# A change to a kernel

A Trainium2 kernel in raw Bass. Each change is traced through the code before it is run; then its result is given, and at the end why.

## The inputs

From the reference program:

~~~python
D_MODEL = 1024
BATCH = 1
SEQ = 256
DEPTH = 2
DEC_BATCH = 8
DEC_SEQ = 4
PAST_LEN = 2048
PAGE_SIZE = 128
D_MIX = D_MODEL
D_A = D_MIX // 4
D_B = D_MIX // 4
D_C = D_MIX // 4
D_D = D_MIX - D_A - D_B - D_C
CONV_A_W = 31
CONV_C_W = 3
CHUNK = 128
N_HEADS_B = 4
HD_B = D_B // N_HEADS_B
POOL_WINDOWS = (2, 4, 8, 16)
N_POOL_GROUPS = 4
POOL_GC = D_D // N_POOL_GROUPS
POOL_PAST = 15
D_IN = 2 * D_A + 2 * D_B + 3 * D_C + D_D
SPLIT_POINTS = (D_A, 2 * D_A, 2 * D_A + D_B, 2 * D_A + 2 * D_B, 2 * D_A + 2 * D_B + D_C,
                2 * D_A + 2 * D_B + 2 * D_C, 2 * D_A + 2 * D_B + 3 * D_C)
D_FF = (7 * D_MODEL) // 2
N_EXPERTS = 8
TOP_K = 2
MOE_BLOCK = 128
N_DENSE = (DEPTH + 1) // 2
N_MOE = DEPTH // 2
ALPHA = (2.0 * DEPTH) ** 0.25
BETA = (8.0 * DEPTH) ** -0.25
LN_EPS = 1e-5
kernel_name = "hymba_conv_gmlp_pool_deepnorm_decode"
~~~

The reference program's inputs, by name, type and shape:

~~~text
x_prompt: float32 [1, 256, 1024]
x_sample: float32 [8, 4, 1024]
state_conv_a: float32 [2, 8, 30, 256]
state_conv_c: float32 [2, 8, 2, 256]
state_pool_d: float32 [2, 8, 15, 256]
ln_in_g: float32 [1024]
ln_in_b: float32 [1024]
w_in: float32 [2, 1024, 2048]
conv_a_w: float32 [2, 31, 256]
conv_a_b: float32 [2, 256]
ln_a_g: float32 [2, 256]
ln_a_b: float32 [2, 256]
ln_v_g: float32 [2, 256]
ln_v_b: float32 [2, 256]
w_s: float32 [2, 4, 128, 128]
b_s: float32 [2, 4, 128]
conv_c_w: float32 [2, 3, 256]
w_pool: float32 [2, 4, 64, 64]
pool_scale: float32 [2, 256]
w_out: float32 [2, 1024, 1024]
ln_mix_g: float32 [2, 1024]
ln_mix_b: float32 [2, 1024]
w_ff_gate: float32 [1, 1024, 3584]
w_ff_up: float32 [1, 1024, 3584]
w_ff_down: float32 [1, 3584, 1024]
w_router: float32 [1, 1024, 8]
w_e_gate: float32 [1, 8, 1024, 3584]
w_e_up: float32 [1, 8, 1024, 3584]
w_e_down: float32 [1, 8, 3584, 1024]
ln_ffn_g: float32 [2, 1024]
ln_ffn_b: float32 [2, 1024]
~~~

## The kernel

This version passes the check below. Parts that the changes do not touch are left out, as marked.

~~~python
from contextlib import ExitStack
import numpy as np
import concourse.bass as bass
from concourse import mybir
ALU = mybir.AluOpType
ACT = mybir.ActivationFunctionType
AX_X = mybir.AxisListType.X
F32 = mybir.dt.float32
F32R = mybir.dt.float32r
I32 = mybir.dt.int32
P = 128
DEPTH, D_MODEL, SEQ, DEC_BATCH, DEC_SEQ = 2, 1024, 256, 8, 4
N_SAMPLE = DEC_BATCH * DEC_SEQ
TOKENS = SEQ + N_SAMPLE
KB = D_MODEL // P
MB = 2
# ... lines 17 to 19 left out
D_FF, N_EXPERTS = 3584, 8
# ... lines 21 to 23 left out
TT = 3
# ... lines 25 to 36 left out
MAX_EXTRA = 2 * TOKENS // (W + 1)
# ... lines 38 to 47 left out
VEC_ALL = 2 * KB + DEPTH * VEC_LAYER
# ... lines 49 to 51 left out
CST_ALL = sum(n for _, n in CST)
# ... lines 53 to 59 left out
def vec_at(name, layer=None):
# ... lines 61 to 75 left out
def build(nc, t_in, t_out):
    ctx = ExitStack()
    with ctx:
# ... lines 79 to 98 left out
        vec = sb("vec", [P, VEC_ALL])
        cst = sb("cst", [P, CST_ALL])
# ... lines 101 to 104 left out
        ws_s = sb("ws_s", [N_SAMPLE, DEPTH, HEADS, N_SAMPLE])
        bs = sb("bs", [P, DEPTH, MB, TOKENS])
        w_pool = sb("w_pool", [P, DEPTH, MB, P])
# ... lines 108 to 113 left out
        bank = [ctx.enter_context(nc.psum_tensor(f"bank{i}", [P, 512], F32)) for i in range(8)]
# ... lines 115 to 133 left out
        v_tok, at = part(work, at, TT, MB * P)
        assert at <= FB * TOKENS
        dd = sig
# ... lines 137 to 168 left out
        def const(name, dims=None):
            a, n = cst_at(name)
            v = cst[:, a:a + n]
            return v.rearrange("p (a b) -> p a b", a=dims) if dims else v
        ident = const("ident")
        before = const("before")
        ring_in = [sem(f"ring_in{i}") for i in range(SLOTS)]
        x_in, vec_in, cst_in, par_in = sem("x_in"), sem("vec_in"), sem("cst_in"), sem("par_in")
        past_a, past_c, past_d = sem("past_a"), sem("past_c"), sem("past_d")
        ones_ready, setup = sem("ones_ready"), sem("setup")
# ... lines 179 to 182 left out
        z_ready, z_act, z_dve = sem("z_ready"), sem("z_act"), sem("z_dve")
        conv_a, conv_c, gated_c = sem("conv_a"), sem("conv_c"), sem("gated_c")
        v_turned, v_tok_dve, v_tok_act = sem("v_turned"), sem("v_tok_dve"), sem("v_tok_act")
        mixed_b, b_sum, y_b = sem("mixed_b"), sem("b_sum"), sem("y_b")
        pool_step, mapped_d, y_d = sem("pool_step"), sem("mapped_d"), sem("y_d")
# ... lines 188 to 221 left out
        for layer in range(DEPTH):
            for j, c in enumerate(Z_CHUNKS):
                stream.append((in_chunk(t_in["w_in"][layer], c), z_ready, 16 * layer + FPC * (j + 1)))
            for j in range(KB // FPC):
                stream.append((in_chunk(t_in["w_out"][layer], j), proj_ready, KB * proj_uses + FPC * (j + 1)))
            proj_uses += 1
            if layer == 0:
                for g in range(GROUPS):
                    stream.append((in_chunk(t_in["w_ff_gate"][0], g), gate_ready, FPC * (g + 1)))
                    stream.append((in_chunk(t_in["w_ff_up"][0], g), up_ready, FPC * (g + 1)))
                for g in range(GROUPS):
                    done = (down_chunk, FPC * (g + 1)) if g < GROUPS - 1 else (proj_ready, 8 * proj_uses + 8)
                    stream.append((down_rows(t_in["w_ff_down"][0], g), *done))
# ... lines 235 to 248 left out
            c = START + p
            eng.wait_ge(ring_in[c % SLOTS], i * (16 * CPI // SLOTS) + 16 * (c // SLOTS + 1))
        def slot_of(c):
            return ring[c % SLOTS][:, :].rearrange("p (k n) -> p k n", n=FPC * P)
        def down_of(c):
            return ring[c % SLOTS][:, :].rearrange("p (k n) -> p k n", n=D_MODEL)
        def before_split(p):
            return [(kind, g) for g in range(E_GROUPS) for kind, at in (
                ("silu", item_place["up", g, 1] + 2),
                ("act", item_place["up", g, 1] + 3),
                ("parts", item_place["gate", g + 1, 1] + 3 if g + 1 < E_GROUPS else CPI),
            ) if min(at, CPI) == p]
        CUT_AHEAD = 2
        def in_cuts(stage):
            return KB * ["in", "y0", "mix0", "ffn0", "y1"].index(stage)
        Y_ORDER = [6, 7, 4, 5, 2, 3, 0, 1]
        block = ctx.enter_context(nc.Block())
        @block.sync
        def _(sp):
# ... lines 268 to 273 stand in the diff
                slot = down_of(c) if src.shape[2] == D_MODEL else slot_of(c)
                sp.dma_start(slot, src).then_inc(ring_in[c % SLOTS], 16)
            names = {"gate": "w_e_gate", "up": "w_e_up", "down": "w_e_down"}
            def load_item(i, expert):
                for p, (kind, g, half) in enumerate(item_chunks):
                    c = START + p
                    sp.wait_ge(lo_done, i * CPI + (c - SLOTS + 1))
                    w = t_in[names[kind]][0]
                    if kind == "down":
                        rows = GC // 2
                        at = g * GC + half * rows
                        src = w[bass.ds(expert, 1), at:at + rows, :]
                        slot = down_of(c)
                    else:
                        rows = D_MODEL // 2
                        src = w[bass.ds(expert, 1), half * rows:(half + 1) * rows, g * GC:(g + 1) * GC]
                        slot = ring[c % SLOTS][:, :].rearrange("p (k n) -> p k n", n=GC)
                    src = src.rearrange("e (k p) n -> p (e k) n", p=P)
                    sp.dma_start(slot, src).then_inc(ring_in[c % SLOTS], 16)
            with sp.Fori(0, N_EXPERTS) as i:
                load_item(i, i)
            sp.wait_ge(table_ready, 1)
            n_items = sp.value_load(table[0:1, 0:1], min_val=N_EXPERTS, max_val=N_EXPERTS + MAX_EXTRA)
            with sp.If(n_items > N_EXPERTS):
                with sp.Fori(N_EXPERTS, n_items) as i:
                    expert = sp.value_load(table[0:1, bass.ds(i - (N_EXPERTS - 1), 1)],
                                           min_val=0, max_val=N_EXPERTS - 1)
                    load_item(i, expert)
            y_out = t_out["y_t"].rearrange("(k p) t -> p k t", p=P)
            for half in range(2):
                sp.wait_ge(ln_out, LN_AT["ffn1"] + 4 * (half + 1))
                sp.dma_start(y_out[:, 4 * half:4 * half + 4, :], h[:, 4 * half:4 * half + 4, :]).then_inc(st_y, 16)
            sp.wait_ge(st_y, 32)
        @block.tensor
        def _(pe):
            mm = nc.tensor.matmul
            def ln_sums(name, x, sq, weights, ready):
                n, nb = LNS.index(name), LN_BLOCKS[name]
                for b in range(nb):
                    ready(b)
                    last = mm(bank[6][:, 0:TOKENS], weights[:, :], x[:, b, :], start=(b == 0), stop=(b == nb - 1))
                last.then_inc(ln_mean, 1)
                yield
                for b in range(nb):
                    pe.wait_ge(ln_sq, LN_AT[name] + b + 1)
                    last = mm(bank[7][:, 0:TOKENS], weights[:, :], sq[:, b, :], start=(b == 0), stop=(b == nb - 1))
# ... lines 320 to 325 stand in the diff
                              ident[0:rows, 0:rows], start=True, stop=True)
                last.then_inc(ln_spread, 1)
                yield
            def large_ln(name, ready):
                for _ in ln_sums(name, r if name != "in" else h, sq_l, ones_model, ready):
                    pass
            def w_parts(out, c, at, hi, lo, first, last):
                w1, w2 = w_hi[c % SPLIT][:, at:at + P], w_lo[c % SPLIT][:, at:at + P]
                for n, (w, x) in enumerate(((w1, hi), (w1, lo), (w2, hi))):
                    ins = mm(out, w, x, start=(first and n == 0), stop=(last and n == 2), skip_group_check=True)
                return ins
            def z_block(layer, n, c0):
                if n % FPC == 0:
                    pe.wait_ge(lo_done, c0 + n // FPC + 1)
                if n >= 6:
                    if n - 6 in Z_BY_ACT:
                        pe.wait_ge(z_act, len(Z_BY_ACT) * layer + Z_BY_ACT.index(n - 6) + 1)
                    else:
# ... lines 344 to 348 left out
                    last = w_parts(bank[n % 6][:, 0:TOKENS], c0 + n // FPC, k * FPC * P + at, x_hi[:, k, :],
                                   x_lo[:, k, :], k == 0, k == KB - 1)
                last.then_inc(z_ready, 1)
            def mixer(layer, c0):
                name_v, name_a = f"v{layer}", f"a{layer}"
                ln_v = ln_sums(name_v, gv, sq_s, ones_mix,
                               lambda b: pe.wait_ge(z_act, 10 * layer + 3 + b))
                ln_a = ln_sums(name_a, acc_a, sq_s, ones_mix,
                               lambda b: (pe.wait_ge(conv_a, MB * TAPS_A * (layer + 1)),
                                          pe.wait_ge(summed_s, 2 * MB * (layer + 1))))
                for n in range(8):
                    z_block(layer, n, c0)
                next(ln_v)
                for n in range(8, 11):
                    z_block(layer, n, c0)
                next(ln_v)
                for n in range(11, 13):
                    z_block(layer, n, c0)
# ... lines 367 to 377 stand in the diff
                        last = nc.tensor.transpose(bank[6][:, t * 256 + b * P:t * 256 + (b + 1) * P],
                                                   vn[:, b, t * P:(t + 1) * P], ident)
                last.then_inc(v_turned, 1)
# ... lines 381 to 386 stand in the diff
                for b in range(MB):
                    for half in range(2):
                        head, lo = 2 * b + half, 64 * half
                        for t in range(2):
                            mm(bank[b][lo:lo + 64, t * P:(t + 1) * P], v_tok[:, t, head * 64:head * 64 + 64],
                               ws_t[:, layer, head, :], start=True, stop=True)
# ... lines 393 to 398 stand in the diff
                for d in range(KB):
                    if d % FPC == 0:
                        pe.wait_ge(lo_done, c1 + d // FPC + 1)
                    for j, k in enumerate(Y_ORDER):
                        if d == 0:
                            pe.wait_ge(in_lo_done, in_cuts(f"y{layer}") + j + 1)
                        if d == 0 and j == 0:
                            pe.wait_ge(ln_xn, LN_AT[name_a] + MB)
                        last = w_parts(bank[(6 + d) % 8][:, 0:TOKENS], c1 + d // FPC, k * FPC * P + d % FPC * P,
                                       x_hi[:, k, :], x_lo[:, k, :], j == 0, j == KB - 1)
                    last.then_inc(proj_ready, 1)
                return c1 + KB // FPC
            def dense(c0):
                for g in range(GROUPS):
                    for which, ready in ((0, gate_ready), (1, up_ready)):
                        c = c0 + 2 * g + which
                        pe.wait_ge(lo_done, c + 1)
                        for f in range(FPC * g, FPC * (g + 1)):
# ... lines 417 to 422 left out
                                               k * FPC * P + f % FPC * P, x_hi[:, k, :], x_lo[:, k, :],
                                               k == 0, k == KB - 1)
                            last.then_inc(ready, 1)
                c0 += 2 * GROUPS
                pe.wait_ge(act_done, FB)
                for f in range(FB):
                    c = c0 + f // FPC
                    if f % FPC == 0:
                        pe.wait_ge(lo_done, c + 1)
                    pe.wait_ge(act_lo_done, f + 1)
                    at = f % 2 * TOKENS
                    for d in range(KB):
                        last = w_parts(bank[(6 + d) % 8][:, 0:TOKENS], c, f % FPC * D_MODEL + d * P,
                                       ad_hi[:, at:at + TOKENS], ad_lo[:, at:at + TOKENS], f == 0, f == FB - 1)
                        if f == FB - 1:
                            last.then_inc(proj_ready, 1)
                    if f < FB - 1:
                        last.then_inc(down_chunk, 1)
# ... lines 441 to 451 stand in the diff
            large_ln("ffn0", lambda b: pe.wait_ge(r_ready, KB + b + 1))
            c = mixer(1, c)
            large_ln("mix1", lambda b: pe.wait_ge(r_ready, 2 * KB + b + 1))
            pe.wait_ge(ln_out, LN_AT["mix1"] + KB)
            for t in range(TT):
                rows = TILE_ROWS[t]
                for k in range(KB):
                    last = mm(bank[0][0:rows, t * 8:t * 8 + 8], h[:, k, t * P:t * P + rows], w_router[:, k, :],
                              start=(k == 0), stop=(k == KB - 1))
            last.then_inc(logits_ready, 1)
            for t in range(TT):
                rows = TILE_ROWS[t]
                for half in range(2):
                    for k in range(4):
                        last = nc.tensor.transpose(bank[2 + 2 * t + half][0:rows, k * P:(k + 1) * P],
                                                   h[:, 4 * half + k, t * P:t * P + rows], ident)
                    last.then_inc(h_turned, 1)
            pe.wait_ge(chosen_ready, 1)
            for t in range(TT):
                for s in range(t + 1):
                    mm(bank[1][:, t * 8:t * 8 + 8], (before if s == t else ones)[:, :], chosen[:, s, :],
                       start=(s == 0), stop=(s == t))
            for s in range(TT):
                last = mm(bank[1][:, 24:32], ones[:, :], chosen[:, s, :], start=(s == 0), stop=(s == TT - 1))
            last.then_inc(pos_ready, 1)
            def gather(n):
                pe.wait_ge(sel_ready, n + 1)
                for k in range(KB):
                    for t in range(TT):
                        rows = TILE_ROWS[t]
                        last = mm(bank[2 + k // 4][:, k % 4 * W:(k % 4 + 1) * W],
# ... lines 483 to 486 left out
            def parts(out, hi, lo, w_at, columns, first, last):
                slot = w_at % SPLIT
                for n, (x, w) in enumerate(((hi, w_hi), (hi, w_lo), (lo, w_hi))):
                    ins = mm(out, x, w[slot][:, columns], start=(first and n == 0), stop=(last and n == 2),
# ... lines 491 to 497 left out
            n_items = pe.value_load(table[0:1, 0:1], min_val=N_EXPERTS, max_val=N_EXPERTS + MAX_EXTRA)
            with pe.Fori(0, n_items) as i:
# ... lines 500 to 550 left out
                for d in range(KB):
# ... lines 552 to 557 left out
                    mm(bank[[2, 3, 6, 7][d % 4]][:, 0:TOKENS], y_tok[:, d * P:(d + 1) * P], scat[:, :],
                       start=True, stop=True).then_inc(scattered, 1)
            pe.wait_ge(added, n_items * KB + KB)
            large_ln("ffn1", lambda b: None)
        @block.scalar
        def _(act):
            A = nc.scalar.activation
            def v_at(name, layer, b):
                a = vec_at(name, layer) + b
                return vec[:, a:a + 1]
            def ln_squares(name, x, sq):
                for b in range(LN_BLOCKS[name]):
                    act.wait_ge(ln_xc, LN_AT[name] + b + 1)
                    A(sq[:, b, :], x[:, b, :], ACT.Square).then_inc(ln_sq, 1)
            def ln_gain(name, x, out, g, bias, func=ACT.Identity):
                for b in range(LN_BLOCKS[name]):
                    act.wait_ge(ln_xn, LN_AT[name] + b + 1)
                    A(out[:, b, :], x[:, b, :], func, scale=vec[:, g + b:g + b + 1],
                      bias=vec[:, bias + b:bias + b + 1]).then_inc(ln_out, 1)
            def z_out(layer, n, func, *outs):
                act.wait_ge(z_ready, 16 * layer + n + 1)
                b = bank[n % 6]
                if len(outs) == 1:
                    last = A(outs[0], b[:, 0:TOKENS], func)
                else:
                    A(outs[0], b[:, 0:SEQ], func)
                    last = A(outs[1], sample_cols(b), func)
                last.then_inc(z_act, 1)
            def cut(c):
# ... lines 587 to 592 left out
                A(w_hi[c % SPLIT][:, :], ring[c % SLOTS][:, :], ACT.Copy).then_inc(hi_done, 1)
            def cut_rows(x, ks):
                for k in ks:
                    A(x_hi[:, k, :], x[:, k, :], ACT.Copy).then_inc(in_hi_done, 1)
            def mixer(layer, c0):
                for b in range(MB):
                    z_out(layer, b, ACT.Sigmoid, sig[:, b, :])
                cut(c0 + 3)
                cut(c0 + 4)
                for b in range(MB):
                    z_out(layer, 4 + b, ACT.Gelu, gv[:, b, :])
                cut(c0 + 5)
                for b in range(MB):
                    z_out(layer, 6 + b, ACT.Gelu, gu[:, b, :])
                cut(c0 + 6)
                if layer:
                    act.wait_ge(pool_step, 8)
                    act.wait_ge(st_d, 64)
                for b in range(MB):
                    z_out(layer, 8 + b, ACT.Copy, prompt_of(ext_d, b, POOL_PAST),
                          samples_of(ext_d, b, POOL_PAST, POOL_PAST, POOL_PAST + DEC_SEQ))
                cut(c0 + 7)
                ln_squares(f"v{layer}", gv, sq_s)
                for b in range(MB):
                    z_out(layer, 10 + b, ACT.Copy, cc[:, b, :])
                cut(c0 + 8)
# ... lines 619 to 631 stand in the diff
                act.wait_ge(z_dve, len(Z_BY_DVE) * (layer + 1))
                cut_rows(y, [4, 5])
                act.wait_ge(y_b, 2 * (layer + 1))
                cut_rows(y, [2, 3])
                ln_gain(f"a{layer}", acc_a, y, vec_at("ln_a_g", layer), vec_at("ln_a_b", layer), ACT.Silu)
                act.wait_ge(ln_out, LN_AT[f"a{layer}"] + MB)
                cut_rows(y, [0, 1])
                for c in range(c0 + 11, c0 + 15):
                    if c < START + CUT_AHEAD:
                        cut(c)
            def large_ln(name, g, bias, cut_after=False):
                x = h if name == "in" else r
                ln_squares(name, x, sq_l)
                if name == "in":
                    cut(0)
                    cut(1)
                for b in range(KB):
                    act.wait_ge(ln_xn, LN_AT[name] + b + 1)
                    A(h[:, b, :], x[:, b, :], ACT.Identity, scale=vec[:, g + b:g + b + 1],
                      bias=vec[:, bias + b:bias + b + 1]).then_inc(ln_out, 1)
# ... lines 652 to 657 left out
            act.wait_ge(vec_in, 16)
# ... lines 659 to 662 left out
            for g in range(GROUPS):
                for f in range(FPC * g, FPC * (g + 1)):
# ... lines 665 to 667 left out
                    A(gate_d[:, f % 2, :], bank[2 * (f % 3)][:, 0:TOKENS], ACT.Silu).then_inc(silu_done, 1)
                cut(DENSE_AT + 2 * g + 3)
                cut(DENSE_AT + 2 * g + 4)
            for g in range(GROUPS):
                for f in range(FPC * g, FPC * (g + 1)):
# ... lines 673 to 675 left out
                    A(ad_hi[:, f % 2 * TOKENS:(f % 2 + 1) * TOKENS], act_d[:, f, :], ACT.Copy).then_inc(act_hi_done, 1)
# ... lines 677 to 683 left out
            for t in range(TT):
                rows = TILE_ROWS[t]
                act.wait_ge(h_turned, 2 * t + 2)
                A(h_tok[0:rows, t, 512:1024], bank[3 + 2 * t][0:rows, :], ACT.Copy).then_inc(h_tok_act, 1)
            act.wait_ge(route, 5)
            A(col[:, 2, :], col[:, 2, :], ACT.Exp).then_inc(exp_done, 1)
            def tokens_hi(n):
                for half in range(2):
                    act.wait_ge(gathered, n * 2 + half + 1)
                    A(x_hi[:, 4 * half:4 * half + 4, 0:W], bank[2 + half][:, :].rearrange("p (k n) -> p k n", k=4),
                      ACT.Copy).then_inc(x_hi_done, 1)
            tokens_hi(0)
            act.wait_ge(table_ready, 1)
            n_items = act.value_load(table[0:1, 0:1], min_val=N_EXPERTS, max_val=N_EXPERTS + MAX_EXTRA)
            with act.Fori(0, n_items) as i:
                for p in range(CPI + 1):
                    for kind, g in before_split(p):
                        if kind == "silu":
# ... lines 702 to 704 left out
                            A(gate_e[:, g % 2, :], bank[2 * (g % 2)][:, :], ACT.Silu).then_inc(e_silu, 1)
                        if kind == "parts":
                            act.wait_ge(a_turned, i * E_GROUPS + g + 1)
                            A(a_hi, bank[6][:, :].rearrange("p (f n) -> p f n", f=GB),
                              ACT.Copy).then_inc(a_hi_done, 1)
                        if kind == "act" and g == 0:
                            act.wait_ge(sel_turned, i + 1)
                            A(scat[:, :], bank[7][:, 0:TOKENS], ACT.Copy).then_inc(scat_ready, 1)
                    if CUT_AHEAD <= p < CPI:
                        item_arrived(act, i, p)
                        act.wait_ge(chunk_done, i * CPI + p + 1)
                        A(w_hi[(START + p) % SPLIT][:, :], ring[(START + p) % SLOTS][:, :], ACT.Copy).then_inc(hi_done, 1)
                tokens_hi(i + 1)
                with act.If(i < n_items - 1):
                    for p in range(CUT_AHEAD):
                        item_arrived(act, i + 1, p)
                        act.wait_ge(chunk_done, i * CPI + CPI + p + 1)
                        A(w_hi[(START + p) % SPLIT][:, :], ring[(START + p) % SLOTS][:, :], ACT.Copy).then_inc(hi_done, 1)
                act.wait_ge(chunk_done, i * CPI + SPLIT + CPI)
                A(y_tok[:, 512:1024], bank[5][:, :], ACT.Copy).then_inc(yt_act, 1)
            large_ln("ffn1", vec_at("ln_ffn_g", 1), vec_at("ln_ffn_b", 1))
        @block.vector
        def _(dve):
            V = nc.vector
            def v_at(name, layer, b):
                a = vec_at(name, layer) + b
                return vec[:, a:a + 1]
# ... lines 732 to 747 left out
                n = LNS.index(name)
                dve.wait_ge(ln_var, n + 1)
                for t in range(TT):
                    rows = TILE_ROWS[t]
                    last = V.tensor_tensor_reduce(out=diag[0:rows, t, 0:rows], in0=bank[7][0:rows, t * P:t * P + rows],
                                                  in1=ident[0:rows, 0:rows], scale=1.0, scalar=LN_EPS, op0=ALU.mult,
                                                  op1=ALU.add, accum_out=var_tok[0:rows, t:t + 1])
                last.then_inc(ln_ve, 1)
            def ln_scale(name, x):
                dve.wait_ge(ln_spread, LNS.index(name) + 1)
                for b in range(LN_BLOCKS[name]):
                    V.tensor_tensor(x[:, b, :], x[:, b, :], bank[7][:, 0:TOKENS], ALU.mult).then_inc(ln_xn, 1)
            def residual(use, cuts={}):
                for d in range(KB):
                    dve.wait_ge(proj_ready, KB * use + d + 1)
                    V.scalar_tensor_tensor(out=r[:, d, :], in0=h[:, d, :], scalar=ALPHA,
                                           in1=bank[(6 + d) % 8][:, 0:TOKENS], op0=ALU.mult,
                                           op1=ALU.add).then_inc(r_ready, 1)
# ... lines 766 to 772 stand in the diff
                    n = 2 + b
                    dve.wait_ge(z_ready, 16 * layer + n + 1)
                    dve.wait_ge(z_act, 10 * layer + b + 1)
                    V.tensor_tensor(prompt_of(ext_a, b, PAST_A), bank[n % 6][:, 0:SEQ], sig[:, b, 0:SEQ], ALU.mult)
                    V.tensor_tensor(samples_of(ext_a, b, PAST_A, PAST_A, PAST_A + DEC_SEQ),
                                    sample_cols(bank[n % 6]), sample_cols(sig[:, b, :]),
                                    ALU.mult).then_inc(z_dve, 1)
                cut(c0 + 3)
                cut(c0 + 4)
                def gated():
                    dve.wait_ge(past_c, 64 * (layer + 1))
                    if layer:
                        dve.wait_ge(st_c, 64)
                    for b in range(MB):
                        n = 12 + b
                        dve.wait_ge(z_ready, 16 * layer + n + 1)
                        dve.wait_ge(z_act, 10 * layer + 9 + b)
                        V.tensor_tensor(prompt_of(ext_c, b, PAST_C), bank[n % 6][:, 0:SEQ], cc[:, b, 0:SEQ], ALU.mult)
                        V.tensor_tensor(samples_of(ext_c, b, PAST_C, PAST_C, PAST_C + DEC_SEQ),
# ... lines 792 to 821 left out
                dve.wait_ge(v_turned, 2 * layer + 1)
                V.tensor_copy(v_tok[:, 0:2, :], bank[6][:, :].rearrange("p (t n) -> p t n", t=2)).then_inc(v_tok_dve, 1)
                n_out = LEN_C - PAST_C
                for tap in range(TAPS_C):
                    for b in range(MB):
                        w = v_at("conv_c_w", layer, tap * MB + b)
                        src, out = ext_c[:, b, tap:tap + n_out], acc_c[:, b, 0:n_out]
                        if tap == 0:
                            dve.wait_ge(z_dve, 6 * layer + 3 + b)
                            V.tensor_scalar(out, src, w, None, ALU.mult).then_inc(conv_c, 1)
                        else:
                            dve.wait_ge(conv_c, 6 * layer + 2 * (tap - 1) + b + 1)
                            V.scalar_tensor_tensor(out=out, in0=src, scalar=w, in1=out, op0=ALU.mult,
                                                   op1=ALU.add).then_inc(conv_c, 1)
                for b in range(MB):
                    n = 14 + b
                    dve.wait_ge(z_ready, 16 * layer + n + 1)
                    dve.wait_ge(conv_c, 6 * layer + 5 + b)
                    V.tensor_tensor(y[:, 4 + b, 0:SEQ], bank[n % 6][:, 0:SEQ], acc_c[:, b, 0:SEQ], ALU.mult)
                    rows = acc_c[:, b, SEQ + PAST_C:LEN_C].rearrange("p (s l) -> p s l", s=DEC_BATCH)[:, :, 0:DEC_SEQ]
# ... lines 842 to 847 stand in the diff
                    dve.wait_ge(b_sum, 2 * layer + b + 1)
                    V.tensor_tensor(y[:, 2 + b, :], cc[:, b, :], gu[:, b, :], ALU.mult).then_inc(y_b, 1)
                cut(c0 + 10)
                ln_centre(f"a{layer}", acc_a)
                ln_variance(f"a{layer}")
                for j in range(2, 6):
                    cut_one(y, f"y{layer}", j, Y_ORDER[j])
                ln_scale(f"a{layer}", acc_a)
                for j in range(6, 8):
                    cut_one(y, f"y{layer}", j, Y_ORDER[j])
            V.memset(ones_model[:, :], 1.0 / D_MODEL)
            V.memset(minus_half[:, :], -0.5)
            V.memset(var_tok[:, :], 1.0)
            V.memset(ones_mix[:, :], 1.0 / (MB * P))
            V.memset(ones[:, :], 1.0).then_inc(ones_ready, 1)
            V.memset(ext_a[:, :, 0:PAST_A], 0.0)
            V.memset(ext_c[:, :, 0:PAST_C], 0.0)
            V.memset(ext_d[:, :, 0:POOL_PAST], 0.0)
            V.memset(sum_a[:, :, 0:1], 0.0).then_inc(ones_ready, 1)
            ln_centre("in", h)
            dve.wait_ge(cst_in, 16)
            cut(0)
            cut(1)
            ln_variance("in")
# ... lines 872 to 878 stand in the diff
            ln_centre("mix0", r)
            cut(DENSE_AT + 2)
            ln_variance("mix0")
            ln_scale("mix0", r)
            cut_rows(h, "mix0", range(KB))
            dve.wait_ge(st_v, 64)
            for g in range(GROUPS):
                for f in range(FPC * g, FPC * (g + 1)):
                    dve.wait_ge(silu_done, f + 1)
                    dve.wait_ge(up_ready, f + 1)
                    V.tensor_tensor(act_d[:, f, :], gate_d[:, f % 2, :], bank[2 * (f % 3) + 1][:, 0:TOKENS],
                                    ALU.mult).then_inc(act_done, 1)
                    cut(DENSE_AT + 3 + f)
            for g in range(GROUPS):
                for f in range(FPC * g, FPC * (g + 1)):
                    dve.wait_ge(act_hi_done, f + 1)
                    at = f % 2 * TOKENS
                    V.tensor_tensor(ad_lo[:, at:at + TOKENS], act_d[:, f, :], ad_hi[:, at:at + TOKENS].bitcast(F32),
# ... lines 897 to 923 left out
            V.tensor_copy(logit[0:N_SAMPLE, 2, :], bank[0][0:N_SAMPLE, 16:24]).then_inc(route, 1)
# ... lines 925 to 1011 left out
            n_items = dve.value_load(table[0:1, 0:1], min_val=N_EXPERTS, max_val=N_EXPERTS + MAX_EXTRA)
            with dve.Fori(0, n_items) as i:
                for t in range(TT):
                    rows = TILE_ROWS[t]
                    last = V.tensor_scalar(sel_w[0:rows, t, :], const("slot")[0:rows, :],
                                           item_pos[0:rows, t, bass.ds(i, 1)], item_gate[0:rows, t, bass.ds(i, 1)],
                                           ALU.is_equal, ALU.mult)
                last.then_inc(sel_w_ready, 1)
                for p in range(CPI + 1):
                    for kind, g in before_split(p):
                        if kind == "act":
                            dve.wait_ge(e_silu, i * E_GROUPS + g + 1)
                            dve.wait_ge(chunk_done, i * CPI + SPLIT + item_place["up", g, 1] + 1)
                            V.tensor_tensor(gate_e[:, g % 2, :], gate_e[:, g % 2, :], bank[2 * (g % 2) + 1][:, :],
                                            ALU.mult).then_inc(e_act, 1)
                            if g == 3:
                                select(sel, bass.ds(i + 1, 1), sel_ready)
                        if kind == "parts":
                            dve.wait_ge(a_hi_done, i * E_GROUPS + g + 1)
                            V.tensor_tensor(a_lo, bank[6][:, :].rearrange("p (f n) -> p f n", f=GB),
                                            a_hi.bitcast(F32), ALU.subtract).then_inc(a_lo_done, 1)
                    if CUT_AHEAD <= p < CPI:
                        dve.wait_ge(hi_done, i * CPI + START + p + 1)
# ... lines 1035 to 1047 stand in the diff
                                    ALU.add).then_inc(added, 1)
            ln_centre("ffn1", r)
            ln_variance("ffn1")
            ln_scale("ffn1", r)
# ... lines 1052 to 1059 stand in the diff
                G.dma_start(ws_s[:, layer, :, :], t_in["ws_s"][layer].rearrange("h j i -> j h i")).then_inc(par_in, 16)
                G.dma_start(bs[:, layer, :, :], t_in["bs_t"][layer].rearrange("(k p) t -> p k t", p=P)).then_inc(par_in, 16)
            G.dma_start(w_router[:, :, :], t_in["w_router"][0].rearrange("(k p) e -> p k e", p=P)).then_inc(par_in, 16)
            pool.wait_ge(pool_set, 1)
            for layer in range(DEPTH):
                for half in range(2):
                    lo = 64 * half
                    G.dma_start(w_pool[lo:lo + 64, layer, :, lo:lo + 64],
                                t_in["w_pool"][layer].rearrange("(b two) c d -> two c b d", two=2)[half]).then_inc(par_in, 16)
            def load_past(layer):
                for ext, past, src, done in ((ext_a, PAST_A, "past_a", past_a), (ext_c, PAST_C, "past_c", past_c),
                                             (ext_d, POOL_PAST, "past_d", past_d)):
                    for b in range(MB):
                        v = samples_of(ext, b, past, 0, past)
                        s = t_in[src][layer, b * P:(b + 1) * P]
                        for half in range(2):
                            lo = 4 * half
                            G.dma_start(v[:, lo:lo + 4, :], s[:, lo:lo + 4, :]).then_inc(done, 16)
            load_past(0)
            pool.wait_ge(par_in, PARAMS * 16)
            for layer in range(DEPTH):
                G.affine_select(out=ws_t[:, layer, :, :], in_=ws_t[:, layer, :, :], compare_op=ALU.is_ge, fill=0.0,
                                base=0, pattern=[[0, HEADS], [1, CHUNK]], channel_multiplier=-1)
            w4 = ws_s[:, :, :, :].rearrange("p l h i -> p (l h) i")
            G.affine_select(out=w4, in_=w4, compare_op=ALU.is_ge, fill=0.0, base=0,
                            pattern=[[0, DEPTH * HEADS], [1, N_SAMPLE]], channel_multiplier=-1).then_inc(pool_set, 1)
            pool.wait_ge(pool_set, 2)
            w5 = ws_s[:, :, :, :].rearrange("p l h (s i) -> p (l h) s i", s=DEC_BATCH)
            G.affine_select(out=w5, in_=w5, compare_op=ALU.is_ge, fill=0.0, base=0,
                            pattern=[[0, DEPTH * HEADS], [-DEC_SEQ, DEC_BATCH], [0, DEC_SEQ]],
                            channel_multiplier=1).then_inc(setup, 1)
            def layer_norm_root(name):
                n = LNS.index(name)
                pool.wait_ge(ln_ve, n + 1)
                G.tensor_tensor(rstd_tok[:, :], var_tok[:, :], minus_half[:, :], ALU.pow).then_inc(ln_rs, 1)
            def pooling(layer):
                base = 8 * layer
                pool.wait_ge(past_d, 64 * (layer + 1))
                pool.wait_ge(z_act, 10 * layer + 8)
                n = LEN_D
                def add(dst, src, p0, b0, shift, lo):
                    return G.tensor_tensor(dst[p0:P, b0:MB, lo:n], src[p0:P, b0:MB, lo:n],
                                           src[p0:P, b0:MB, lo - shift:n - shift], ALU.add)
# ... lines 1103 to 1108 stand in the diff
                add(sum_b, sum_a, 64, 1, 8, 15).then_inc(pool_step, 1)
                pool.wait_ge(pool_step, base + 4)
                inv = const("inv_count", MB)
                for lo, s in ((0, sum_a), (64, sum_b)):
                    hi = lo + 64
                    G.tensor_tensor(dd[lo:hi, :, 0:SEQ], s[lo:hi, :, POOL_PAST:POOL_PAST + SEQ],
                                    inv[lo:hi, :, 0:SEQ], ALU.mult)
                    for b in range(MB):
                        last = G.tensor_tensor(sample_cols(dd[:, b, :])[lo:hi],
                                               samples_of(s, b, POOL_PAST, POOL_PAST, POOL_PAST + DEC_SEQ)[lo:hi],
                                               sample_cols(inv[:, b, :])[lo:hi], ALU.mult)
                    last.then_inc(pool_step, 1)
                pool.wait_ge(pool_step, base + 6)
                G.tensor_tensor(dd[:, :, 0:SEQ], dd[:, :, 0:SEQ], ext_d[:, :, POOL_PAST:POOL_PAST + SEQ],
                                ALU.subtract).then_inc(pool_step, 1)
                for b in range(MB):
                    last = G.tensor_tensor(sample_cols(dd[:, b, :]), sample_cols(dd[:, b, :]),
                                           samples_of(ext_d, b, POOL_PAST, POOL_PAST, POOL_PAST + DEC_SEQ), ALU.subtract)
                last.then_inc(pool_step, 1)
            def store_rows(layer, ext, past, name, done):
                for b in range(MB):
                    G.dma_start(t_out[name + "_p"][layer, b * P:(b + 1) * P], ext[:, b, SEQ:SEQ + past]).then_inc(done, 16)
                    G.dma_start(t_out[name + "_s"][layer, b * P:(b + 1) * P],
                                samples_of(ext, b, past, DEC_SEQ, DEC_SEQ + past)).then_inc(done, 16)
            layer_norm_root("in")
# ... lines 1134 to 1139 stand in the diff
                    taps = vec[:, at + b:at + b + MB * (TAPS_A - 1) + 1:MB]
                    for l in range(DEC_SEQ):
                        last = G.tensor_tensor(prod_s[b][:, :, l, :], samples_of(ext_a, b, PAST_A, l, l + TAPS_A),
# ... lines 1143 to 1152 stand in the diff
                for b in range(MB):
                    G.dma_start(t_out["v_p"][layer, b * P:(b + 1) * P], vn[:, b, SEQ - CHUNK:SEQ]).then_inc(st_v, 16)
                    G.dma_start(t_out["v_s"][layer, b * P:(b + 1) * P], vn[:, b, SEQ:TOKENS]).then_inc(st_v, 16)
                if layer + 1 < DEPTH:
                    pool.wait_ge(z_dve, 6 * layer + 6)
                    for s in (st_a, st_c, st_d):
                        pool.wait_ge(s, 64 * (layer + 1))
                    load_past(layer + 1)
                layer_norm_root(f"mix{layer}")
                layer_norm_root(f"ffn{layer}")
            for s in (st_a, st_c, st_d, st_v):
                pool.wait_ge(s, 64 * DEPTH)
PARAMS = 3 * DEPTH + 1 + 2 * DEPTH
_OUTS = {"y_t": (D_MODEL, TOKENS), "conv_a_p": (DEPTH, MB * P, PAST_A), "conv_a_s": (DEPTH, MB * P, DEC_BATCH, PAST_A),
         "conv_c_p": (DEPTH, MB * P, PAST_C), "conv_c_s": (DEPTH, MB * P, DEC_BATCH, PAST_C),
         "pool_d_p": (DEPTH, MB * P, POOL_PAST), "pool_d_s": (DEPTH, MB * P, DEC_BATCH, POOL_PAST),
         "v_p": (DEPTH, MB * P, CHUNK), "v_s": (DEPTH, MB * P, N_SAMPLE)}
def constants():
# ... lines 1171 to 1174 left out
    pos = np.concatenate([np.arange(SEQ), np.full(N_SAMPLE, SEQ)])
# ... lines 1176 to 1184 left out
def kernel(**inputs):
# ... lines 1186 to 1188 left out
    arrays = {"cst": constants()}
    rows = np.concatenate([x["x_prompt"].reshape(SEQ, D_MODEL), x["x_sample"].reshape(N_SAMPLE, D_MODEL)])
    arrays["x_t"] = rows.T
    vecs = [x["ln_in_g"].reshape(-1, P), x["ln_in_b"].reshape(-1, P)]
    for layer in range(DEPTH):
        vecs += [x[name][layer].reshape(-1, P) for name, _ in VEC]
    arrays["vec"] = np.concatenate(vecs).T
    for name, src in (("past_a", "state_conv_a"), ("past_c", "state_conv_c"), ("past_d", "state_pool_d")):
# ... lines 1197 to 1201 left out
    for name in ("w_in", "w_out", "w_pool", "w_router", "w_ff_gate", "w_ff_up", "w_ff_down", "w_e_gate", "w_e_up", "w_e_down"):
# ... lines 1203 to 1205 left out
    t_in = {k[3:]: nc.dram_tensor(k, v.shape, F32, kind="ExternalInput").ap() for k, v in arrays.items()}
    t_out = {k: nc.dram_tensor(f"out_{k}", s, F32, kind="ExternalOutput").ap() for k, s in _OUTS.items()}
    build(nc, t_in, t_out)
# ... lines 1209 to 1220 left out
~~~

## The check

Each version is built for the chip and then run in the instruction-level simulator with its race detector on. The run must end, and the outputs must be finite and agree with the reference within bounds. A version can fail by a data race, a semaphore race, a deadlock, NaN or inf, wrong values, a read of memory that it has not written, or a refusal by the build. The simulator fills memory that was never written with NaN and refuses most reads of bytes that still belong to an earlier tile. The race detector takes semaphore waits and drains, with what follows from them, as order. Queue order serves between TensorE's matmuls and transposes, except in the row-tile case below; on another engine it does not order a compute instruction's write after an earlier compute instruction's read, whatever the distance. It also counts as data races, when nothing orders them, two engines on one PSUM bank and 32-partition quadrant, reads included; two matmuls from different row tiles of one tiling mode into one bank and quadrant; and two Pool instructions in which different Q7 cores both read or both write the same 16 partitions, the cores being counted from each operand's start partition. A wait on an engine's compute instruction covers its earlier compute instructions. Most reads of SBUF or PSUM bytes last written under another tensor's name are refused, padding included.

## Change 1, to the kernel above

~~~diff
--- before.py
+++ after.py
@@ -268,6 +268,8 @@
             xt = t_in["x_t"].rearrange("(k p) t -> p k t", p=P)
             for half in range(2):
                 sp.dma_start(h[:, 4 * half:4 * half + 4, :], xt[:, 4 * half:4 * half + 4, :]).then_inc(x_in, 16)
+            sp.dma_start(vec[:, :], t_in["vec"]).then_inc(vec_in, 16)
+            sp.dma_start(cst[:, :], t_in["cst"]).then_inc(cst_in, 16)
             for c, (src, _, _) in enumerate(stream):
                 if c >= SLOTS:
                     sp.wait_ge(lo_done, c - SLOTS + 1)
@@ -320,6 +322,8 @@
                 last.then_inc(ln_var, 1)
                 yield
                 pe.wait_ge(ln_rs, n + 1)
+                if name == "in":
+                    pe.wait_ge(cst_in, 16)
                 for t in range(TT):
                     rows = TILE_ROWS[t]
                     last = mm(bank[7][:, t * P:t * P + rows], rstd_tok[0:rows, t:t + 1].broadcast_to([rows, P]),
@@ -367,11 +371,6 @@
                 next(ln_v)
                 for n in range(13, 16):
                     z_block(layer, n, c0)
-                for b in range(MB):
-                    pe.wait_ge(pool_step, 8 * (layer + 1))
-                    pe.wait_ge(z_act, 10 * (layer + 1))
-                    mm(bank[4 + b][:, 0:TOKENS], w_pool[:, layer, b, :], dd[:, b, :],
-                       start=True, stop=True).then_inc(mapped_d, 1)
                 pe.wait_ge(ln_out, LN_AT[name_v] + MB)
                 for t in range(2):
                     for b in range(MB):
@@ -381,6 +380,8 @@
                 for b in range(MB):
                     last = nc.tensor.transpose(bank[7][0:N_SAMPLE, b * P:(b + 1) * P], vn[:, b, SEQ:TOKENS], ident)
                 last.then_inc(v_turned, 1)
+                pe.wait_ge(setup, 1)
+                pe.wait_ge(par_in, PARAMS * 16)
                 pe.wait_ge(v_tok_dve, layer + 1)
                 pe.wait_ge(v_tok_act, layer + 1)
                 pe.wait_ge(z_dve, len(Z_BY_DVE) * layer + 4)
@@ -393,6 +394,11 @@
                         last = mm(bank[b][lo:lo + 64, SEQ:TOKENS], v_tok[0:N_SAMPLE, 2, head * 64:head * 64 + 64],
                                   ws_s[:, layer, head, :], start=True, stop=True)
                     last.then_inc(mixed_b, 1)
+                for b in range(MB):
+                    pe.wait_ge(pool_step, 8 * (layer + 1))
+                    pe.wait_ge(z_act, 10 * (layer + 1))
+                    mm(bank[4 + b][:, 0:TOKENS], w_pool[:, layer, b, :], dd[:, b, :],
+                       start=True, stop=True).then_inc(mapped_d, 1)
                 for _ in ln_a:
                     pass
                 c1 = c0 + len(Z_CHUNKS)
@@ -441,11 +447,7 @@
                 return c0 + GROUPS
             pe.wait_ge(ones_ready, 1)
             pe.wait_ge(x_in, 32)
-            pe.wait_ge(cst_in, 16)
             large_ln("in", lambda b: None)
-            pe.wait_ge(setup, 1)
-            pe.wait_ge(par_in, PARAMS * 16)
-            pe.wait_ge(cst_in, 16)
             c = mixer(0, 0)
             large_ln("mix0", lambda b: pe.wait_ge(r_ready, b + 1))
             c = dense(c)
@@ -619,13 +621,13 @@
                 ln_gain(f"v{layer}", gv, vn, vec_at("ln_v_g", layer), vec_at("ln_v_b", layer))
                 cut(c0 + 9)
                 cut(c0 + 10)
+                act.wait_ge(v_turned, 2 * layer + 2)
+                A(v_tok[0:N_SAMPLE, 2, :], bank[7][0:N_SAMPLE, 0:MB * P], ACT.Copy).then_inc(v_tok_act, 1)
                 act.wait_ge(summed_s, 2 * MB * (layer + 1))
                 for b in range(MB):
                     act.wait_ge(mapped_d, 2 * layer + b + 1)
                     A(y[:, 6 + b, :], bank[4 + b][:, 0:TOKENS], ACT.Copy,
                       scale=v_at("pool_scale", layer, b)).then_inc(y_d, 1)
-                act.wait_ge(v_turned, 2 * layer + 2)
-                A(v_tok[0:N_SAMPLE, 2, :], bank[7][0:N_SAMPLE, 0:MB * P], ACT.Copy).then_inc(v_tok_act, 1)
                 act.wait_ge(y_d, 2 * (layer + 1))
                 cut_rows(y, [6, 7])
                 ln_squares(f"a{layer}", acc_a, sq_s)
@@ -766,7 +768,6 @@
                     if d in cuts:
                         cut(cuts[d])
             def mixer(layer, c0):
-                dve.wait_ge(past_a, 64 * (layer + 1))
                 if layer:
                     dve.wait_ge(st_a, 64)
                 for b in range(MB):
@@ -842,6 +843,7 @@
                     V.tensor_tensor(sample_cols(y[:, 4 + b, :]), sample_cols(bank[n % 6]), rows,
                                     ALU.mult).then_inc(z_dve, 1)
                 cut_rows(y, f"y{layer}", Y_ORDER[:2])
+                dve.wait_ge(par_in, PARAMS * 16)
                 for b in range(MB):
                     dve.wait_ge(mixed_b, 2 * layer + b + 1)
                     V.tensor_tensor(cc[:, b, :], bank[b][:, 0:TOKENS], bs[:, layer, b, :], ALU.add).then_inc(b_sum, 1)
@@ -872,7 +874,7 @@
             ln_scale("in", h)
             cut_rows(h, "in", range(KB))
             cut(2)
-            dve.wait_ge(par_in, PARAMS * 16)
+            dve.wait_ge(vec_in, 16)
             mixer(0, 0)
             n = len(Z_CHUNKS)
             residual(0, {1: n + 3, 3: DENSE_AT, 5: DENSE_AT + 1})
@@ -1035,13 +1037,15 @@
                         V.tensor_tensor(w_lo[(START + p) % SPLIT][:, :], ring[(START + p) % SLOTS][:, :],
                                         w_hi[(START + p) % SPLIT][:, :].bitcast(F32), ALU.subtract).then_inc(lo_done, 1)
                 tokens_lo(i + 1)
-                with dve.If(i < n_items - 1):
-                    for p in range(CUT_AHEAD):
+                def cut_next(p):
+                    with dve.If(i < n_items - 1):
                         dve.wait_ge(hi_done, i * CPI + CPI + START + p + 1)
                         V.tensor_tensor(w_lo[(START + p) % SPLIT][:, :], ring[(START + p) % SLOTS][:, :],
                                         w_hi[(START + p) % SPLIT][:, :].bitcast(F32), ALU.subtract).then_inc(lo_done, 1)
+                cut_next(0)
                 dve.wait_ge(chunk_done, i * CPI + SPLIT + CPI)
                 V.tensor_copy(y_tok[:, 0:512], bank[4][:, :]).then_inc(yt_dve, 1)
+                cut_next(1)
                 for d in range(KB):
                     dve.wait_ge(scattered, i * KB + d + 1)
                     V.tensor_tensor(r[:, d, :], r[:, d, :], bank[[2, 3, 6, 7][d % 4]][:, 0:TOKENS],
@@ -1052,8 +1056,6 @@
         @block.gpsimd
         def _(pool):
             G = nc.gpsimd
-            G.dma_start(vec[:, :], t_in["vec"]).then_inc(vec_in, 16)
-            G.dma_start(cst[:, :], t_in["cst"]).then_inc(cst_in, 16)
             G.memset(w_pool[:, :, :, :], 0.0).then_inc(pool_set, 1)
             for layer in range(DEPTH):
                 G.dma_start(ws_t[:, layer, :, :], t_in["ws_t"][layer].rearrange("h j i -> j h i")).then_inc(par_in, 16)
@@ -1103,6 +1105,7 @@
                 add(sum_a, ext_d, 0, 0, 1, 1).then_inc(pool_step, 1)
                 pool.wait_ge(pool_step, base + 1)
                 add(sum_b, sum_a, 0, 0, 2, 3).then_inc(pool_step, 1)
+                layer_norm_root(f"v{layer}")
                 pool.wait_ge(pool_step, base + 2)
                 add(sum_a, sum_b, 0, 1, 4, 7).then_inc(pool_step, 1)
                 pool.wait_ge(pool_step, base + 3)
@@ -1134,6 +1137,7 @@
             pool.wait_ge(cst_in, 16)
             pool.wait_ge(ones_ready, 2)
             for layer in range(DEPTH):
+                pool.wait_ge(past_a, 64 * (layer + 1))
                 pool.wait_ge(z_dve, 6 * layer + 2)
                 at = vec_at("conv_a_w", layer)
                 for b in range(MB):
@@ -1143,10 +1147,9 @@
                                                taps.unsqueeze(1).broadcast_to([P, DEC_BATCH, TAPS_A]), ALU.mult)
                     last.then_inc(prods, 1)
                 pooling(layer)
+                layer_norm_root(f"a{layer}")
                 store_rows(layer, ext_a, PAST_A, "conv_a", st_a)
                 store_rows(layer, ext_d, POOL_PAST, "pool_d", st_d)
-                layer_norm_root(f"v{layer}")
-                layer_norm_root(f"a{layer}")
                 pool.wait_ge(z_dve, 6 * layer + 4)
                 store_rows(layer, ext_c, PAST_C, "conv_c", st_c)
                 pool.wait_ge(ln_out, LN_AT[f"v{layer}"] + MB)
~~~

### Trace

1. The hunks, in order.
 - SP: loads of `vec` and `cst` after the two `x_in` loads.
 - PE `ln_sums`: `cst_in` wait before the spread of "in".
 - PE mixer: the `w_pool` matmuls (banks 4, 5, `mapped_d`) move from before the transposes to after `mixed_b`; the `setup` and `par_in` waits move in front of the mixing; the early PE waits go.
 - ACT: the `v_tok` copy from bank 7 moves ahead of the `summed_s` and `mapped_d` waits.
 - DVE: the `past_a` wait goes; `par_in` moves to just before the `bs` read; `vec_in` is waited before `mixer(0, 0)`.
 - DVE expert loop: one `If` with two cuts becomes two `If`s around the `y_tok` copy.
 - Pool: `vec`/`cst` loads go; root "v" moves inside `pooling`; a `past_a` wait is added; root "a" moves before the stores.

2. `vec`. Written by the SP DMA, +16 on `vec_in`. ACT has `act.wait_ge(vec_in, 16)`; DVE now waits it before `mixer(0, 0)`, and its printed "in" code uses no `vec`. Pool reads `taps` after `z_dve` 2, which DVE increments after its own `vec_in` wait. Every printed reader is behind the load.

3. `cst`. DVE waits `cst_in` before `ln_variance("in")`, which reads `ident`. Does PE read `ident` sooner? Mean and variance use `ones_model`; the spread is the first possible reader, and `if name == "in": pe.wait_ge(cst_in, 16)` stands before it. Later PE transposes follow on the same queue. Pool waits `cst_in` before the layer loop.

4. Parameters. `par_in` totals 3·2+1+2·2 = 11 DMAs, 176. PE readers are `ws_t`, `ws_s` (mixing), `w_pool` (now after the mixing) and `w_router` (after layer 1). `pe.wait_ge(setup, 1)` and `pe.wait_ge(par_in, PARAMS * 16)` precede all of them. `setup` is on the last affine select and covers the earlier ones. DVE reads `bs` only after its moved wait. Both waits use the final values, so no other increment can meet them early.

5. `past_a`. Does DVE read the past samples without a wait? Its printed write goes to sample positions 30 to 33, and the DMA writes 0 to 29: disjoint. The past is read by Pool's `prod_s` products and by the stores, both after `pool.wait_ge(past_a, 64 * (layer + 1))`. The DVE prompt convolution is in left-out lines; the samples come through `prods` and `summed_s`, so that convolution need not touch them. For layer 1, Pool issues `load_past(1)` after `st_a` 64 and after `ln_ve` of a0. The latter follows PE's `summed_s` wait, so layer 0's product reads are finished. DVE's layer 1 write still waits `st_a` 64.

6. Root "v" inside `pooling`. Pool waits `z_act` 8, adds (step 1), waits, adds (step 2), then waits `ln_ve` of v. Could that be a cycle? `ln_ve` v needs PE's variance after z blocks 8 to 10. Block 8 needs `z_dve` 1 for n=2, block 9 needs `z_dve` 2, and block 10 the ACT read of n=4. None needs `pool_step` in layer 0. In layer 1 ACT needs `pool_step` 8, already reached. ACT squares v after z_act 8. No engine other than Pool itself waits for steps 3 to 8 until PE's `w_pool` matmuls. The LNS order (in, v, a, mix, ffn) is kept, so `ln_rs` values are unchanged.

7. `rstd_tok` and `var_tok`. Root "a" overwrites `rstd_tok` only after `ln_ve` a. That is behind PE's `ln_a` sums, which follow the spread of v. DVE's rewrite of `var_tok` for a lies behind PE's `ln_rs` wait for v. The add after the root still has `pool.wait_ge(pool_step, base + 2)`.

8. Root "v" used to imply that pooling was complete. Work after the v spread now may overlap steps 3 to 8: `vn`, `v_tok`, `acc_c`, `y[:, 4+b]`. Do they share bytes with `sum_a`, `sum_b` or `dd`? `dd = sig`, whose DVE reads ended at `z_dve` 2, before Pool starts. `v_tok` is carved from `work` at the running offset after the other parts. The remaining placements are left out; nothing printed shows an overlap, so this stays a risk only.

9. Moved `mapped_d`. Banks 4, 5 held z blocks 10, 11, read by ACT; `pe.wait_ge(z_act, 10 * (layer + 1))` remains. The mixing uses banks 0, 1, freed by `z_dve` 6·layer+4. PE's later writes to banks 4, 5 (projection d=6, 7) follow `in_lo_done` of all y rows, and rows 6, 7 come from ACT's reads of those banks. `dd` in layer 1 (`sig`) is rewritten by ACT after its `mapped_d` waits.

10. ACT order. The `v_tok` copy waits `v_turned` 2; PE reaches it after `ln_out` v, issued earlier on ACT. PE then waits `v_tok_act`, which is now met before ACT waits `mapped_d`. With ACT's old order this PE order would lock; the two moves match. DVE: `v_tok_dve` precedes its `cut_rows(y, Y_ORDER[:2])`, which needs `y_d`, hence `mapped_d`, hence `mixed_b` matmuls. Those need only `v_tok_dve`, `v_tok_act`, `z_dve` 4 and parameters. `gated()` gives `z_dve` 4; its call is left out, but tap 0 of conv_c waits for it, and nothing it waits for comes from the moved matmuls. No cycle. Banks 6 and 7 are reused by `ln_a` only after both `v_tok` waits.

11. Is `v_tok`'s copy ahead of `summed_s` unsafe? Only if `v_tok` shares bytes with `prod_s`. The running `at` argues against it; the placement of `prod_s` is left out.

12. Root "a" before the stores. `ln_ve` a0 needs DVE's y_b stage, `mapped_d` and `summed_s`; none needs layer 0's stores. In layer 1 DVE needs `st_a` 64 and `st_c` 64 from layer 0, both issued and waited by Pool before it leaves layer 0. `st_v` 64 in dense is likewise issued independently of DVE's later work. Root mix0 comes after `load_past(1)`, which needs `z_dve` 6, already done.

13. Expert loop. `cut_next(0)`, the copy, `cut_next(1)` give the same two `lo_done` increments, in order. ACT's two cuts come before its `chunk_done` final wait, so `hi_done` for p=1 is reachable. Does PE need next-item lo 1 to finish item i's last chunk or scatter? No: it belongs to item i+1. SP's slot release is only later. For the last item, i = n_items−1, both `If`s skip, as on ACT. The `w_lo` slot of p=1 is guarded through `hi_done`, which follows ACT's `chunk_done` wait. For i=0 the values are CPI+START+1 and CPI+START+2, matching.

14. Weighing. No printed line shows a race or cycle. The riskiest new access is ACT's earlier `v_tok` write, together with post-v work overlapping the pooling tail. It is answered by the separate carving `v_tok, at = part(work, at, TT, MB * P)`, and PE's `v_tok_act` wait orders its reader. The version should pass; the remaining doubt is a data race through unseen aliasing.

Verdict before the run: it passes the check (chance of passing: 82 in 100).

### Result

The version passed the check.

## Why change 1 passed

A near version deadlocked:

~~~text
DeadlockException: Deadlock detected!
simulate(): machine quiescent with 20 timeline(s) still parked — deadlock:
  core 0 I-1244: parked on SemWait { wait: SyncWait { sync_type: semaphore, id: 133, ant_name: Some("v_tok_act"), wait_mode: sem_ge_imm, wait_value: Some(1), wait_reg: None }, receive_overhead_ns: 12 }
  core 0 I-5421: parked on SemWait { wait: SyncWait { sync_type: semaphore, id: 138, ant_name: Some("mapped_d"), wait_mode: sem_ge_imm, wait_value: Some(1), wait_reg: None }, receive_overhead_ns: 8 }
[cut]
~~~

From that version to this one:

~~~diff
--- before.py
+++ after.py
@@ -622,4 +622,6 @@
                 cut(c0 + 9)
                 cut(c0 + 10)
+                act.wait_ge(v_turned, 2 * layer + 2)
+                A(v_tok[0:N_SAMPLE, 2, :], bank[7][0:N_SAMPLE, 0:MB * P], ACT.Copy).then_inc(v_tok_act, 1)
                 act.wait_ge(summed_s, 2 * MB * (layer + 1))
                 for b in range(MB):
@@ -627,6 +629,4 @@
                     A(y[:, 6 + b, :], bank[4 + b][:, 0:TOKENS], ACT.Copy,
                       scale=v_at("pool_scale", layer, b)).then_inc(y_d, 1)
-                act.wait_ge(v_turned, 2 * layer + 2)
-                A(v_tok[0:N_SAMPLE, 2, :], bank[7][0:N_SAMPLE, 0:MB * P], ACT.Copy).then_inc(v_tok_act, 1)
                 act.wait_ge(y_d, 2 * (layer + 1))
                 cut_rows(y, [6, 7])
~~~

The change moves the `w_pool` matmuls, which increment `mapped_d`, behind the mixing matmuls on the TensorE queue. The mixing stands behind `pe.wait_ge(v_tok_act, layer + 1)`. The increment of `v_tok_act` comes only from ScalarE's copy of `bank[7]` into `v_tok`. So that copy must not stand behind `act.wait_ge(mapped_d, 2 * layer + b + 1)`. The version keeps this by placing `act.wait_ge(v_turned, 2 * layer + 2)` and the copy ahead of the `summed_s` and `mapped_d` waits. What the copy waits for, `v_turned`, comes from transposes that TensorE issues before its `v_tok_act` wait, so the chain ends.

The near version differs only in those two lines, left in their old place. Its message shows the two halves of the cycle: I-1244 parked on `v_tok_act` with wait value 1, and I-5421 parked on `mapped_d` with wait value 1. These are likely TensorE's wait for layer 0 and ScalarE's wait for layer 0, b = 0; the message does not name the engines. Each engine's only route to the other's increment lies behind its own parked wait. The rule comes from the code and the message: each engine goes through its own instructions in order, and a wait that is not met holds back what follows.

On a chip. No chip run of this version is shown, and a pass in the simulator leaves that open.

The trace in hindsight. The forecast was right. Step 10 decided it: "With ACT's old order this PE order would lock; the two moves match", which is the near version's deadlock. Step 4 holds: the router matmuls stand after layer 1's mixer and after "mix1", behind the waits, `par_in` also covers `bs`, which DVE reads after its own wait, and the count 3·2+1+2·2 = 11, 176, is right. Steps 5, 8 and 11 rested on left-out lines: the DVE convolution and the placements of `prod_s`, `sum_a` and `sum_b`. The pass settles, for the simulator, the aliasing doubt of steps 8, 11 and 14.

To carry over. When matmuls that signal one semaphore are moved behind a wait on another engine's signal, check on that other engine that the signal's producer does not stand behind a wait for the moved matmuls.
